# A change to a kernel

A Trainium2 kernel in raw Bass for eight cores. Each change is traced through the code before it is run; then its result is given, and at the end why.

## The inputs

From the reference program:

~~~python
D_MODEL = 1024
BATCH = 4
SEQ = 8192
DEPTH = 1
CHUNK = 64
MIX_WIDTH = D_MODEL
CONV_WIDTH = MIX_WIDTH // 2
CONV_GROUPS = 8
CONV_K = 3
GMLP_WIDTH = MIX_WIDTH - CONV_WIDTH
GMLP_HEADS = 8
GMLP_HEAD_DIM = GMLP_WIDTH // GMLP_HEADS
GMLP_BLOCK = 128
D_FF = 4 * D_MODEL
IN_PROJ = 3 * CONV_WIDTH + 2 * GMLP_WIDTH
EPS = 1e-6
kernel_name = "hybrid_conv_gmlp_parallel_block"
def setup_inputs(seed: int = 0) -> dict:
    key = jax.random.key(seed)
    ks = jax.random.split(key, 16)
    f32 = jnp.float32
    nrm = lambda k, shape, scale: (jax.random.normal(k, shape, f32) * scale)
    return {
        "x": jax.random.normal(ks[0], (BATCH, SEQ, D_MODEL), f32),
        "norm1_g": 1.0 + nrm(ks[1], (DEPTH, D_MODEL), 0.02),
        "w_in": nrm(ks[2], (DEPTH, D_MODEL, IN_PROJ), D_MODEL ** -0.5),
        "conv_w": nrm(ks[3], (DEPTH, CONV_WIDTH, CONV_K), CONV_K ** -0.5),
        "gmlp_ln_g": 1.0 + nrm(ks[4], (DEPTH, GMLP_WIDTH), 0.02),
        "gmlp_ln_b": nrm(ks[5], (DEPTH, GMLP_WIDTH), 0.02),
        "gmlp_ws": nrm(ks[6], (DEPTH, GMLP_HEADS, GMLP_BLOCK, GMLP_BLOCK), GMLP_BLOCK ** -0.5),
        "gmlp_bs": 1.0 + nrm(ks[7], (DEPTH, GMLP_HEADS, GMLP_BLOCK), 0.02),
        "out_norm_conv_g": 1.0 + nrm(ks[8], (DEPTH, CONV_WIDTH), 0.02),
        "out_norm_gmlp_g": 1.0 + nrm(ks[9], (DEPTH, GMLP_WIDTH), 0.02),
        "w_out": nrm(ks[10], (DEPTH, MIX_WIDTH, D_MODEL), MIX_WIDTH ** -0.5),
        "norm2_g": 1.0 + nrm(ks[11], (DEPTH, D_MODEL), 0.02),
        "w_up": nrm(ks[12], (DEPTH, D_MODEL, D_FF), D_MODEL ** -0.5),
        "w_down": nrm(ks[13], (DEPTH, D_FF, D_MODEL), D_FF ** -0.5),
        "final_g": 1.0 + nrm(ks[14], (D_MODEL,), 0.02),
    }
~~~

## The kernel

This version passes the check below. Parts that the changes do not touch are left out, as marked.

~~~python
import contextlib
import itertools
import numpy as np
import concourse.bass as bass
import concourse.mybir as mybir
from concourse.bass_utils import run_bass_kernel_spmd
F32 = mybir.dt.float32
BF16 = mybir.dt.bfloat16
ALU = mybir.AluOpType
AF = mybir.ActivationFunctionType
NCORES = 8
D = 1024
SEQ = 8192
BATCH = 4
TOK = SEQ * BATCH // NCORES
MT = 512
NMT = TOK // MT
NGRP = NMT // 2
EPS = 1e-6
NPRM = 52
HW = 32
HM = MT // 2
SB = 7
G1, G2, GF, GCONV, GGM, GLN, BLN, CW = 0, 8, 16, 24, 28, 32, 36, 40
class Queue:
    def __init__(self, e):
        self.e = e
        self.had = {}
    def wait_ge(self, sem, value):
        if value > self.had.get(id(sem), 0):
            self.e.wait_ge(sem, value)
            self.had[id(sem)] = value
def step(work, n=1):
    for _ in itertools.islice(work, n):
        pass
def sum_counts():
    order = [("ya", 0), ("yb", 0), ("n2", 0), ("n2", 1), ("n1", 2), ("fn", 0)]
    for g in range(1, NGRP):
        a, b = 2 * g, 2 * g + 1
        order += [("n1", b), ("ya", a), ("yb", a), ("ya", b), ("yb", b), ("n2", a), ("n2", b), ("fn", a - 1)]
        if g < NGRP - 1:
            order.append(("n1", a + 2))
        order.append(("fn", a))
    out, sq, ad = {}, 0, 0
    for i, key in enumerate(order):
        n = 4 if key[0][0] == "y" else 8
        out[key] = (i, sq, ad, n)
        sq, ad = sq + n, ad + n - 1
    return out
def root_counts():
    order = []
    for g in range(NGRP):
        a, b = 2 * g, 2 * g + 1
        order += [("ya", a), ("yb", a), ("ya", b), ("yb", b)]
        if g > 0:
            order.append(("fn", a - 1))
        order.append(("fn", a))
    order += [("t", 0), ("t", 1)]
    return {key: i for i, key in enumerate(order)}
def build_program():
    nc = bass.Bass("TRN2", target_bir_lowering=False)
    xT = nc.dram_tensor("xT", [NMT, 128, 8 * MT], F32, kind="ExternalInput").ap()
    xh = nc.dram_tensor("xh", [128, 8, HW], F32, kind="ExternalInput").ap()
    prm_d = nc.dram_tensor("prm", [128, NPRM], F32, kind="ExternalInput").ap()
    bsf_d = nc.dram_tensor("bsf", [128, 4, 128], F32, kind="ExternalInput").ap()
    wst_d = nc.dram_tensor("wst", [128, 8, 128], F32, kind="ExternalInput").ap()
    wv = nc.dram_tensor("wv", [128, 8, 512], F32, kind="ExternalInput").ap()
    w_in = nc.dram_tensor("w_in", [D, 2560], F32, kind="ExternalInput").ap()
    w_out = nc.dram_tensor("w_out", [D, D], F32, kind="ExternalInput").ap()
    w_up = nc.dram_tensor("w_up", [D, 4096], F32, kind="ExternalInput").ap()
    w_down = nc.dram_tensor("w_down", [4096, D], F32, kind="ExternalInput").ap()
    oT = nc.dram_tensor("oT", [NMT, 128, 8 * MT], F32, kind="ExternalOutput").ap()
    def cut(w):
        return w.rearrange("(k p) n -> p k n", p=128)
# ... lines 75 to 79 left out
    NPIECE = len(pieces)
    SUMS = sum_counts()
    ROOTS = root_counts()
    U = {}
    es = contextlib.ExitStack()
    with es:
        def sb(name, shape, dt):
            return es.enter_context(nc.sbuf_tensor(name, shape, dt))
        def sem(name):
            return es.enter_context(nc.semaphore(name))
        X = [sb(f"X{i}", [128, 8, MT], F32) for i in range(3)]
        HT = sb("HT", [128, 2, 8, MT], BF16)
        SQF = [sb(f"SQF{i}", [128, MT], F32) for i in range(2)]
        SACC = [sb(f"SACC{i}", [128, MT], F32) for i in range(2)]
        SSUM = [sb(f"SSUM{i}", [128, MT], BF16) for i in range(2)]
        RS = [sb(f"RS{i}", [128, MT], F32) for i in range(2)]
        RSF = [sb(f"RSF{i}", [128, MT], F32) for i in range(2)]
        R2 = [sb(f"R2{i}", [128, MT], F32) for i in range(2)]
        MS = [sb(f"MS{i}", [128, MT], F32) for i in range(2)]
        Z = [sb(f"Z{i}", [128, MT + 2], F32) for i in range(2)]
        ZT = sb("ZT", [128, 4, 2], F32)
        YA = sb("YA", [128, 4, MT], F32)
        YB = sb("YB", [128, 4, MT], F32)
        VH = sb("VH", [128, 4, MT], BF16)
        ATY = sb("ATY", [128, 16, MT], BF16)
        RL = [sb(f"RL{i}", [128, MT], F32) for i in range(4)]
        RING = [sb(f"RING{i}", [128, 8, 1024], BF16) for i in range(4)]
        PRM = sb("PRM", [128, NPRM], F32)
        BIAS = sb("BIAS", [128, 4, 128], F32)
        WST = sb("WST", [128, 8, 128], BF16)
        ONESD = sb("ONESD", [128, 128], BF16)
        ONESE = sb("ONESE", [128, 128], BF16)
        ONE1 = sb("ONE1", [128, 64], BF16)
        EPST = sb("EPST", [128, 1], F32)
        LNE = sb("LNE", [128, 2, 4], F32)
        LNS = sb("LNS", [128, 3, 4], F32)
        LNM = sb("LNM", [128, 4, 2], F32)
        BNS = sb("BNS", [128, 4, 6], F32)
        LNR = sb("LNR", [128, 4], F32)
        LNB = sb("LNB", [128, 4], F32)
        PS = [es.enter_context(nc.psum_tensor(f"PS{i}", [128, MT], F32)) for i in range(8)]
        XH = YB[:, 0, 0:8 * HW].rearrange("p (k j) -> p k j", k=8)
        RSH = YB[:, 1, 0:HW]
        CH = YB[:, 2, 0:4 * HW].rearrange("p (c j) -> p c j", c=4)
        ZH = YB[:, 3, 0:4 * HW].rearrange("p (c j) -> p c j", c=4)
        SQH = ATY[:, 0, 0:8 * HW].rearrange("p (k j) -> p k j", k=8)
        HH = ATY[:, 1, 0:8 * HW].rearrange("p (k j) -> p k j", k=8)
        WSF = [RSF[i][:, :].rearrange("p (h i) -> p h i", h=4) for i in range(2)]
        VS = VH[:].rearrange("p t (u j) -> p (t u) j", u=2)
# ... lines 129 to 139 left out
        s_wvl = [sem(f"wv_landed{j}") for j in range(4)]
        s_wv = sem("wv_cast")
        s_w = [sem(f"w_landed{i}") for i in range(NPIECE)]
        s_wvp = sem("wv_piece_landed")
        s_wq = {(i, q): sem(f"wq_landed{i}_{q}") for i in (0, 1, 2, 4) for q in range(4 if i in (1, 4) else 2)}
        s_hta = [sem(f"ht_by_act{h}") for h in range(2)]
        s_htd = sem("ht_by_dve")
        s_pq = sem("squares_for_pe")
        s_sp = sem("pe_square_read")
        s_sq = sem("squares")
        s_ad = sem("square_adds")
        s_ss = sem("ssum_copied")
        s_r2 = sem("r2_done")
        s_lns = sem("v_sums")
        s_lnm = sem("v_variance")
        s_lnr = sem("v_rstd")
        s_lnb = sem("v_bias")
        s_vh = sem("v_normed")
        s_hh = sem("halo_normed")
# ... lines 159 to 173 left out
        def pcol(base, k):
            return PRM[:, base + k:base + k + 1]
        def ybuf(m, which):
            if m < 2 and which == "b":
                return X[2][:, 4 * m:4 * m + 4, :]
            return YA if (m == 0 or (m > 1 and which == "a")) else YB
        def vhat(m):
            return VH if m % 2 == 0 else ATY[:, 12:16, :]
# ... lines 182 to 191 left out
        def x_value(m):
            return 16 * (m // 3 + 1)
        def yn_value(m, which, c):
            return 8 * (m // 2) + (4 if which == "b" else 0) + c + 1
        def at_value(m, p, fc):
            return 32 * (m // 2) + 8 * p + fc + 1
        def root_unused(q, i):
            for (k, m), j in ROOTS.items():
                if j == i - 2 and k == "fn":
                    q.wait_ge(s_fn, 8 * m + 8)
                elif j == i - 2 and k[0] == "y":
                    q.wait_ge(s_yn[m % 2], yn_value(m, k[1], 3))
        def group_of(i, g):
            return 16 * g if i in (0, 1, 2) else 16 * (g + 1)
        block = es.enter_context(nc.Block())
        @block.tensor
        def _(e):
            q = Queue(e)
            taken = [0] * 8
            turn = [0]
            def take(key, b=None):
                if b is None:
                    b = turn[0]
                    turn[0] = (b + 1) % 7
                n = taken[b]
                taken[b] += 1
                U[key] = (b, n + 1)
                if n:
                    q.wait_ge(free[b], n)
                return PS[b], full[b]
# ... lines 222 to 231 left out
            def wait_w(i, g, qs):
                if i in (0, 1, 2) and g == 0 or i == 4 and g > 0:
                    for j in qs:
                        q.wait_ge(s_wq[i, j], 16 * (g if i == 4 else 1))
                else:
                    q.wait_ge(s_w[i], group_of(i, g))
            def project(ps, done, w, rhs, ks, kn=8):
                for k in ks:
                    ins = e.matmul(ps, lhsT=w(k), rhs=rhs(k), start=k == 0, stop=k == kn - 1)
                if ks[-1] == kn - 1:
                    ins.then_inc(done, 1)
            def stat(key, m):
                i, _sq, ad, n = SUMS[key, m]
                ps, done = take((key, m), SB)
                q.wait_ge(s_ad, ad + n - 1)
                ones = ONESE if n == 4 else ONESD
                e.matmul(ps[:, :], lhsT=ones[:, :], rhs=SSUM[i % 2][:, :], start=True, stop=True).then_inc(done, 1)
            def stat_le(m):
                if m < 2:
                    q.wait_ge(s_ss, m + 1)
                    src = SSUM[m]
                else:
                    src = SSUM[SUMS["n1", m][0] % 2]
                ps, done = take(("le", m), SB)
                for t in range(4):
                    ins = e.matmul(ps[:, HW * t:HW * (t + 1)], lhsT=src[:, 128 * t:128 * (t + 1)],
                                   rhs=ONESD[:, 0:HW], start=True, stop=True)
                ins.then_inc(done, 1)
            def first_stat(m, c, ps):
                q.wait_ge(s_pq, 8 * m + c + 1)
                ins = e.matmul(ps[0][:, :], lhsT=ONESD[:, :], rhs=ATY[:, 2 + c, :], start=c == 0, stop=c == 7)
                if c < 7:
                    ins.then_inc(s_sp, 1)
                else:
                    ins.then_inc(ps[1], 1)
            def warm(n, b):
                for _ in range(n):
                    e.matmul(PS[b][:, 0:128], lhsT=ONESD[:, :], rhs=ONESD[:, :], start=True, stop=True)
            def v_tile(m, ts, between=None):
                g, hm = m // 2, m % 2
                for t in ts:
                    if between:
                        between(t)
                    ps, done = take(("v", m, t))
                    for k in range(8):
                        wait_ht(m, False, k)
                        if t == 0 and k == 0 and g > 0:
                            q.wait_ge(s_wvp, 16 * g)
                        ins = e.matmul(ps[:, :], lhsT=HT[:, hm, k, t * 128:(t + 1) * 128], rhs=RING[0][:, k, 512:1024],
                                       start=k == 0, stop=k == 7)
                    ins.then_inc(done, 1)
            def conv_part(m, c, which):
                g, hm = m // 2, m % 2
                slot, off, qq = {"C": (1, 512, 2 + c // 2), "X": (0, 0, c // 2), "B": (1, 0, c // 2)}[which]
                ps, done = take((which, m, c))
                wait_w(slot, g, (qq,))
                wait_ht(m, False, 7)
                project(ps[:, :], done, lambda k: RING[slot][:, k, off + c * 128:off + (c + 1) * 128],
                        lambda k: HT[:, hm, k, :], range(8))
# ... lines 291 to 302 left out
            def conv_pair(m, cs):
                for which in "XC":
                    for c in cs:
                        conv_part(m, c, which)
                if m == 0:
                    halo_z(cs[0] // 2)
                for c in cs:
                    conv_part(m, c, "B")
            def su(m, c):
                g, hm = m // 2, m % 2
                vh = vhat(m)
                ps, done = take(("S", m, c))
                q.wait_ge(s_vh, 4 * m + 4)
                q.wait_ge(s_wsr, 1)
                for t in range(4):
                    for hh in range(2):
                        h = 2 * c + hh
                        ins = e.matmul(ps[64 * hh:64 * hh + 64, t * 128:(t + 1) * 128], lhsT=vh[:, t, h * 64:(h + 1) * 64],
                                       rhs=WST[:, h, :], start=True, stop=True)
                ins.then_inc(done, 1)
                ps, done = take(("U", m, c))
                wait_w(2, g, (c // 2,))
                project(ps[:, :], done, lambda k: RING[2][:, k, c * 128:(c + 1) * 128], lambda k: HT[:, hm, k, :], range(8))
            def y_stat_pe(m, which):
                ps, done = take(("y" + which, m), SB)
                for c in range(4):
                    q.wait_ge(s_pq, 16 + (4 if which == "b" else 0) + c + 1)
                    ins = e.matmul(ps[:, :], lhsT=ONESE[:, :], rhs=VH[:, c, :], start=c == 0, stop=c == 3)
                ins.then_inc(done, 1)
            def out_part(m, dc, es_, ps, done):
                q.wait_ge(s_yn[m % 2], yn_value(m, "b" if es_[-1] > 3 else "a", 3))
                project(ps[:, :], done, lambda k: RING[3][:, k, dc * 128:(dc + 1) * 128],
                        lambda k: ATY[:, (m % 2) * 8 + k, :], es_)
            def out_proj(m, stats, early=0):
                wait_w(3, m // 2, ())
                split = [take(("out", m, dc)) for dc in range(early)]
                for dc in range(early):
                    out_part(m, dc, range(0, 4), *split[dc])
                for dc in range(8):
                    if dc in stats:
                        stats[dc]()
                    if dc < early:
                        out_part(m, dc, range(4, 8), *split[dc])
                    else:
                        out_part(m, dc, range(8), *take(("out", m, dc)))
            def up(m, p, stats=()):
                hm = m % 2
                for fc in range(8):
                    if fc in stats:
                        stats[fc]()
                    ps, done = take(("up", m, p, fc))
                    wait_w(4 + 2 * p, m // 2, range(4))
                    for k in range(8):
                        wait_ht(m, True, k)
                        ins = e.matmul(ps[:, :], lhsT=RING[(4 + 2 * p) % 4][:, k, fc * 128:(fc + 1) * 128],
                                       rhs=HT[:, hm, k, :], start=k == 0, stop=k == 7)
                    ins.then_inc(done, 1)
# ... lines 360 to 363 left out
                def part(dc, ks, ps, done):
                    q.wait_ge(s_at[hm], at_value(m, p, ks[-1]))
                    project(ps[:, :], done, lambda k: RING[slot][:, k, dc * 128:(dc + 1) * 128],
                            lambda k: ATY[:, hm * 8 + k, :], ks)
# ... lines 368 to 442 left out
                su(1, c)
            for g in range(NGRP):
                a, b = 2 * g, 2 * g + 1
                last = g == NGRP - 1
                if g > 0:
                    v_tile(a, range(4))
                    for c in range(4):
                        for which in "CXB":
                            conv_part(a, c, which)
                    for c in range(4):
                        su(a, c)
                    v_tile(b, range(4), lambda t: stat("n1", b) if t == 3 else None)
                    for c in range(4):
                        for which in "CXB":
                            conv_part(b, c, which)
                            if c == 0:
                                {"C": stat_le, "X": lambda m: stat("ya", a), "B": lambda m: stat("yb", a)}[which](b)
                    for c in range(4):
                        su(b, c)
                if g == 0:
                    out_proj(a, {1: lambda: y_stat_pe(b, "a"), 5: lambda: y_stat_pe(b, "b")}, 4)
                else:
                    out_proj(a, {4: lambda: stat("ya", b), 7: lambda: stat("yb", b)})
                out_proj(b, {}, 4)
                for p in range(4):
                    up(a, p, {1: lambda: stat("n2", a)} if p == 0 else {})
                    if p < 3:
                        if p == 0:
                            up(b, 0, {2: lambda: stat("n2", b)})
                        elif p == 1 and g > 0:
                            up(b, 1, {2: lambda: stat("fn", a - 1)})
                        else:
                            up(b, p)
# ... lines 476 to 488 left out
                def tail_part(dc, ks, ps, done):
                    q.wait_ge(s_at[1], at_value(b, 3, ks[-1]))
                    project(ps[:, 0:HM], done, lambda k: RING[slot][:, k, dc * 128:(dc + 1) * 128],
                            lambda k: ATY[:, 8 + k, lo:lo + HM], ks)
# ... lines 493 to 510 left out
        def _(e):
            q = Queue(e)
            own = [0]
            def mark(ins):
                ins.then_inc(s_dv, 1)
                own[0] += 1
                return own[0]
            def landed(key):
                b, n = U[key]
                q.wait_ge(full[b], n)
                return PS[b], free[b]
            def read_before(key):
                b, n = U[key]
                q.wait_ge(free[b], n)
            def adds(key, m):
                i, sq, ad, n = SUMS[key, m]
                acc = SACC[i % 2]
                for c in range(1, n):
                    q.wait_ge(s_sq, sq + c + 1)
                    j = ad + c - 1
                    if c > 1:
                        q.wait_ge(s_ad, j)
                    if c < n - 1:
                        dst = acc
                    else:
                        dst = SSUM[i % 2]
                        before = [k for k, v in SUMS.items() if v[0] == i - 2]
                        for k in before:
                            b, u = U[("le", k[1]) if k[0] == "n1" else k]
                            q.wait_ge(full[b], u)
                        if i < 2:
                            b, u = U["le", i]
                            q.wait_ge(full[b], u)
                    e.tensor_tensor(out=dst[:, :], in0=acc[:, :], in1=SQF[j % 2][:, :], op=ALU.add).then_inc(s_ad, 1)
                    yield
            def y_root(m, which):
                ps, done = landed(("y" + which, m))
                r = RS[ROOTS["y" + which, m] % 2]
                root_unused(q, ROOTS["y" + which, m])
                e.scalar_tensor_tensor(out=r[:, :], in0=MS[m % 2][:, :], scalar=EPS, in1=ps[:, :], op0=ALU.mult,
                                       op1=ALU.add).then_inc(done, 1)
            def y_scale(m, which):
                src = ybuf(m, which)
                gb, eb = (GCONV, 0) if which == "a" else (GGM, 4)
                i = ROOTS["y" + which, m]
                for c in range(4):
                    q.wait_ge(s_rs, i + 1)
                    e.scalar_tensor_tensor(out=ATY[:, (m % 2) * 8 + eb + c, :], in0=src[:, c, :], scalar=pcol(gb, c),
                                           in1=RS[i % 2][:, :], op0=ALU.mult, op1=ALU.mult).then_inc(s_yn[m % 2], 1)
                    yield
            def final_scale(m):
                i = ROOTS["fn", m]
                for k in range(8):
                    q.wait_ge(s_rs, i + 1)
                    e.scalar_tensor_tensor(out=X[m % 3][:, k, :], in0=X[m % 3][:, k, :], scalar=pcol(GF, k),
                                           in1=RS[i % 2][:, :], op0=ALU.mult, op1=ALU.mult).then_inc(s_fn, 1)
                    yield
            def ln_eps(m):
                ps, done = landed(("le", m))
                v = ps[:, 0:4 * HW].rearrange("p (t j) -> p t j", t=4)
                if m > 1:
                    q.wait_ge(s_lnm, 2 * (m - 2) + 2)
                e.tensor_scalar(out=LNE[:, m % 2, :], in0=v[:, :, 0], scalar1=8.0 * EPS if m < 2 else EPS,
                                scalar2=EPS * EPS, op0=ALU.mult, op1=ALU.add).then_inc(done, 1)
            def v_variance_sums(m, u):
                ts = slice(2 * u, 2 * u + 2)
                q.wait_ge(s_lns, 8 * (m - 2) + 4 * u + 4)
                q.wait_ge(s_lnb, 2 * m - 2 + u + 1)
                w = mark(e.tensor_scalar(out=LNM[:, ts, 0], in0=LNS[:, 0, ts], scalar1=1.0 / 512.0, scalar2=None,
                                         op0=ALU.mult))
                q.wait_ge(s_dv, w)
                w = mark(e.tensor_tensor(out=LNS[:, 2, ts], in0=LNM[:, ts, 0], in1=LNM[:, ts, 0], op=ALU.mult))
                q.wait_ge(s_dv, w)
                mark(e.scalar_tensor_tensor(out=LNM[:, ts, 1], in0=LNS[:, 1, ts], scalar=1.0 / 512.0,
                                            in1=LNS[:, 2, ts], op0=ALU.mult, op1=ALU.subtract))
            def v_variance(m, u):
                ts = slice(2 * u, 2 * u + 2)
                q.wait_ge(s_dv, own[0])
                read_before(("le", m))
                e.tensor_tensor(out=LNM[:, ts, 1], in0=LNM[:, ts, 1], in1=LNE[:, m % 2, ts],
                                op=ALU.add).then_inc(s_lnm, 1)
            def v_bias(m, u):
                ts = slice(2 * u, 2 * u + 2)
                q.wait_ge(s_lnr, 2 * m + u + 1)
                e.scalar_tensor_tensor(out=LNB[:, ts], in0=LNM[:, ts, 0], scalar=-1.0, in1=LNR[:, ts], op0=ALU.mult,
                                       op1=ALU.mult).then_inc(s_lnb, 1)
            def v_bn(m, t):
                ps, done = landed(("v", m, t))
                if m > 0:
                    q.wait_ge(s_dv, own[0])
                w = mark(e.bn_stats(out=BNS[:, t, :], in_=ps[:, :]))
                return w
            def v_bn2(m, t, w):
                q.wait_ge(s_dv, w)
                if m > 0:
                    q.wait_ge(s_lnb, t // 2 + 1)
                mark(e.bn_aggr(out=LNM[:, t, :], in_=BNS[:, t, :]))
# ... lines 608 to 612 left out
            def take_rl():
                i = rl[0]
                rl[0] = (i + 1) % 4
                if i in rl_read:
                    read_before(rl_read[i])
                return i
            def conv_c(m, c):
                i = take_rl()
                rl_read[i] = ("X", m, c)
                ps, done = landed(("C", m, c))
                q.wait_ge(s_r2, m + 1)
                e.tensor_tensor(out=RL[i][:, :], in0=ps[:, :], in1=R2[m % 2][:, :], op=ALU.mult).then_inc(done, 1)
                return i
# ... lines 626 to 636 left out
            def conv_join(m, c, z):
                zb = Z[z % 2]
                q.wait_ge(s_dv, tail_of[c])
                w = mark(e.tensor_copy(out=zb[:, 0:2], in_=ZT[:, c, :]))
                q.wait_ge(s_dv, w)
                read_before(("X", m, c))
                tail_of[c] = mark(e.tensor_copy(out=ZT[:, c, :], in_=zb[:, MT:MT + 2]))
                return w
# ... lines 645 to 654 left out
            def conv_b(m, c, w):
                y = ybuf(m, "a")
                ps, done = landed(("B", m, c))
                q.wait_ge(s_dv, w)
                e.tensor_tensor(out=y[:, c, :], in0=ps[:, :], in1=y[:, c, :], op=ALU.mult).then_inc(done, 1)
            def conv(m, behind):
                z = w = 0
                for c in range(4):
                    i = conv_c(m, c)
                    z1 = conv_x(m, c, i)
                    w1 = conv_join(m, c, z1)
                    if c > 0:
                        conv_b(m, c - 1, conv_taps(m, c - 1, z, w))
                    z, w = z1, w1
                    behind(c)
                conv_b(m, 3, conv_taps(m, 3, z, w))
            def conv_pair(m, cs, work=(), n=0):
# ... lines 672 to 687 left out
                for c, w in zip(cs, ww):
                    conv_b(m, c, w)
            def su(m, c, work=(), n=0):
                i = take_rl()
                rl_read[i] = ("U", m, c)
                y = ybuf(m, "b")
                ps, done = landed(("S", m, c))
                bias = BIAS[:, c, :].unsqueeze(1).broadcast_to([128, 4, 128])
                e.scalar_tensor_tensor(out=RL[i][:, :].rearrange("p (t i) -> p t i", t=4),
                                       in0=ps[:, :].rearrange("p (t i) -> p t i", t=4), scalar=pcol(GLN, c), in1=bias,
                                       op0=ALU.mult, op1=ALU.add).then_inc(done, 1)
                step(work, n and 1)
                ps, done = landed(("U", m, c))
                read_before(("S", m, c))
                e.tensor_tensor(out=y[:, c, :], in0=ps[:, :], in1=RL[i][:, :], op=ALU.mult).then_inc(done, 1)
                step(work, n - 1 if n else 0)
            added = {}
            def add_x(key, m, dc):
                ps, done = landed(key)
                if (m, dc) in added:
                    read_before(added[m, dc])
                added[m, dc] = key
                e.tensor_tensor(out=X[m % 3][:, dc, :], in0=ps[:, :], in1=X[m % 3][:, dc, :], op=ALU.add).then_inc(done, 1)
            def out_proj(m, work, n):
                for dc in range(8):
                    add_x(("out", m, dc), m, dc)
                    step(work, n)
            ups = [0]
            def up(m, p, work=(), skip=0):
                hm = m % 2
                for fc in range(8):
                    r = ups[0]
                    ups[0] += 1
                    if r >= 4:
                        was = relu_order[r - 4]
                        q.wait_ge(s_at[was[0] % 2], at_value(*was))
                    relu_order.append((m, p, fc))
                    if r % 4 in rl_read:
                        read_before(rl_read.pop(r % 4))
                    ps, done = landed(("up", m, p, fc))
                    q.wait_ge(s_rsf, m + 1)
                    e.scalar_tensor_tensor(out=RL[r % 4][:, :], in0=ps[:, :], scalar=0.0, in1=RSF[hm][:, :], op0=ALU.max,
                                           op1=ALU.mult).then_inc(done, 1)
                    if fc >= skip:
                        step(work)
            relu_order = []
            def down(m, p, work=(), skip=0):
                for dc in range(8):
                    add_x(("dn", m, p, dc), m, dc)
                    if dc >= skip:
                        step(work)
# ... lines 739 to 743 left out
            def cast_wv(k):
                q.wait_ge(s_wvl[k // 2], 16)
                e.tensor_copy(out=RING[0][:, k, 512:1024], in_=X[2][:, k, :]).then_inc(s_wv, 1)
            def gain(m, k):
                q.wait_ge(s_x[m][k // 2], 16)
                e.tensor_scalar(out=HT[:, m, k, :], in0=X[m][:, k, :], scalar1=pcol(G1, k), scalar2=None,
                                op0=ALU.mult).then_inc(s_htd, 1)
# ... lines 751 to 780 left out
            def halo(k):
                q.wait_ge(s_hr, 1)
                e.scalar_tensor_tensor(out=HH[:, k, :], in0=XH[:, k, :], scalar=pcol(G1, k), in1=RSH, op0=ALU.mult,
                                       op1=ALU.mult).then_inc(s_hh, 1)
# ... lines 785 to 848 left out
            for g in range(NGRP):
                a, b = 2 * g, 2 * g + 1
                last = g == NGRP - 1
                if g > 0:
                    v_variance_sums(a, 0)
                    v_variance(a, 0)
                    v_bias(a, 0)
                    v_variance_sums(a, 1)
                    v_variance(a, 1)
                    v_bias(a, 1)
                    n1b = adds("n1", b)
                    conv(a, lambda c: step(n1b, 1 if c > 0 else 0))
                    for c in range(4):
                        su(a, c, n1b, 1)
                    step(n1b, 8)
                    step(adds("ya", a), 3)
                    work = adds("yb", a)
                    step(work, 2)
                    ln_eps(b)
                    v_variance_sums(b, 0)
                    v_variance(b, 0)
                    step(work, 1)
                    y_root(a, "a")
                    scale_a, scale_b = y_scale(a, "a"), y_scale(a, "b")
                    step(scale_a, 2)
                    v_bias(b, 0)
                    step(scale_a, 2)
                    v_variance_sums(b, 1)
                    v_variance(b, 1)
                    v_bias(b, 1)
                    def behind(c):
                        if c == 0:
                            y_root(a, "b")
                        else:
                            step(scale_b, 1 if c < 3 else 2)
                    conv(b, behind)
                    for c in range(4):
                        su(b, c)
                    step(adds("ya", b), 3)
                work = adds("yb", b) if g > 0 else iter(())
                add_x(("out", a, 0), a, 0)
                step(work, 1)
                add_x(("out", a, 1), a, 1)
                step(work, 2)
                add_x(("out", a, 2), a, 2)
                y_root(b, "a")
                add_x(("out", a, 3), a, 3)
                work = y_scale(b, "a")
                add_x(("out", a, 4), a, 4)
# ... lines 898 to 952 left out
        def _(e):
            q = Queue(e)
            own = [0]
            def mark(ins):
                ins.then_inc(s_ac, 1)
                own[0] += 1
                return own[0]
            def landed(key):
                b, n = U[key]
                q.wait_ge(full[b], n)
                return PS[b], free[b]
            def read_before(key):
                b, n = U[key]
                q.wait_ge(free[b], n)
            def squares(key, m, src, made):
                i, sq, ad, n = SUMS[key, m]
                for c in range(n):
                    made(c)
                    if c == 0:
                        dst = SACC[i % 2]
                        before = [v for v in SUMS.values() if v[0] == i - 2]
                        for v in before:
                            q.wait_ge(s_ad, v[2] + v[3] - 1)
                    else:
                        j = ad + c - 1
                        dst = SQF[j % 2]
                        if j > 1:
                            q.wait_ge(s_ad, j - 1)
                    e.activation(out=dst[:, :], in_=src[:, c, :], func=AF.Square).then_inc(s_sq, 1)
                    yield
            def y_squares(m, which):
                return squares("y" + which, m, ybuf(m, which),
                               lambda c: read_before(("B" if which == "a" else "U", m, c)))
            def x_landed(m):
                return lambda c: q.wait_ge(s_x[m % 3][c // 2], x_value(m))
            def n1_root(m):
                hm = m % 2
                ps, done = landed(("n1", m))
                w = mark(e.activation(out=R2[hm][:, :], in_=ps[:, :], func=AF.Ln, bias=EPST[:, :], scale=1.0))
                if m < 2:
                    e.activation(out=SSUM[m][:, :], in_=ps[:, :], func=AF.Identity).then_inc(s_ss, 1)
                e.activation(out=MS[hm][:, :], in_=ps[:, :], func=AF.Identity, bias=EPST[:, :], scale=1.0).then_inc(done, 1)
                q.wait_ge(s_ac, w)
                e.activation(out=R2[hm][:, :], in_=R2[hm][:, :], func=AF.Exp, scale=-1.0).then_inc(s_r2, 1)
            def y_root(m, which):
                r = RS[ROOTS["y" + which, m] % 2]
                read_before(("y" + which, m))
                w = mark(e.activation(out=r[:, :], in_=r[:, :], func=AF.Ln))
                q.wait_ge(s_ac, w)
                e.activation(out=r[:, :], in_=r[:, :], func=AF.Exp, scale=-0.5).then_inc(s_rs, 1)
            def fn_root(m):
                i = ROOTS["fn", m]
                r = RS[i % 2]
                root_unused(q, i)
                ps, done = landed(("fn", m))
                e.activation(out=r[:, :], in_=ps[:, :], func=AF.Ln, bias=EPST[:, :], scale=1.0).then_inc(done, 1)
                read_before(("fn", m))
                e.activation(out=r[:, :], in_=r[:, :], func=AF.Exp, scale=-0.5).then_inc(s_rs, 1)
            def n2_root(m):
                r = RSF[m % 2]
                ps, done = landed(("n2", m))
                e.activation(out=r[:, :], in_=ps[:, :], func=AF.Ln, bias=EPST[:, :], scale=1.0).then_inc(done, 1)
                read_before(("n2", m))
                e.activation(out=r[:, :], in_=r[:, :], func=AF.Exp, scale=-0.5).then_inc(s_rsf, 1)
            def gain(m, base, k):
                e.activation(out=HT[:, m % 2, k, :], in_=X[m % 3][:, k, :], func=AF.Identity,
                             scale=pcol(base, k)).then_inc(s_hta[m % 2], 1)
            def gains1(m):
                for k in range(8):
                    q.wait_ge(s_x[m % 3][k // 2], x_value(m))
                    landed(("up", m - 2, 3, 7))
                    gain(m, G1, k)
                    yield
            def gains2(m):
                for k in range(8):
                    landed(("U", m, 3))
                    read_before(("out", m, k))
                    gain(m, G2, k)
                    yield
            def v_root(m, u):
                ts = slice(2 * u, 2 * u + 2)
                q.wait_ge(s_lnm, 2 * m + u + 1)
                w = mark(e.activation(out=LNR[:, ts], in_=LNM[:, ts, 1], func=AF.Ln))
                q.wait_ge(s_ac, w)
                e.activation(out=LNR[:, ts], in_=LNR[:, ts], func=AF.Exp, scale=-0.5).then_inc(s_lnr, 1)
            def v_norm(m, t):
                ps, done = landed(("v", m, t))
                q.wait_ge(s_lnb, 2 * m + t // 2 + 1)
                vn[0] += 1
                w = 4 * m + t + 1
                ins = e.activation(out=vhat(m)[:, t, :], in_=ps[:, :], func=AF.Identity, bias=LNB[:, t:t + 1],
                                   scale=LNR[:, t:t + 1])
                ins.then_inc(done, 1)
            vn = [0]
            def v_done():
                e.activation(out=LNS[:, 2, 0:1], in_=EPST[:, :], func=AF.Identity).then_inc(s_vh, 4)
            def v_sums(m, t):
                ps, done = landed(("v", m, t))
                vh = vhat(m)
                if t == 0:
                    q.wait_ge(s_lnm, 2 * m)
                w = e.activation(out=vh[:, t, :], in_=ps[:, :], func=AF.Identity, accum_out=LNS[:, 0, t:t + 1])
                w.then_inc(s_lns, 1)
                q.wait_ge(s_lns, 8 * (m - 2) + 2 * t + 1)
                w = e.activation(out=vh[:, t, :], in_=ps[:, :], func=AF.Square, accum_out=LNS[:, 1, t:t + 1])
                w.then_inc(s_lns, 1)
            def tap(m, c):
                read_before(("X", m, c))
                if m > 1:
                    q.wait_ge(s_yn[(m - 1) % 2], yn_value(m - 1, "a", c))
                e.activation(out=ybuf(m, "a")[:, c, :], in_=Z[zs[0] % 2][:, 2:2 + MT], func=AF.Identity,
                             scale=pcol(CW, 3 * c + 2)).then_inc(s_tap, 1)
                zs[0] += 1
            zs = [0]
            ups = [0]
            def relu2(m, p, work=(), n=0, roots=None):
                hm = m % 2
                for fc in range(8):
# ... lines 1071 to 1077 left out
                    else:
                        landed(("out", m, 7))
                    e.activation(out=ATY[:, hm * 8 + fc, :], in_=RL[r % 4][:, :], func=AF.Square).then_inc(s_at[hm], 1)
                    step(work, n)
            for j in range(4):
                e.dma_start(out=X[2][:, 2 * j:2 * j + 2, :], in_=wv[:, 2 * j:2 * j + 2, :]).then_inc(s_wvl[j], 16)
            q.wait_ge(s_cst, 1)
            e.activation(out=LNB[:, 0:1], in_=EPST[:, :], func=AF.Ln).then_inc(s_eps, 1)
            q.wait_ge(s_prm, 16)
            def sq_pe(m, c):
                if m == 1:
                    if c < 7:
                        q.wait_ge(s_sp, c + 1)
                    else:
                        landed(("n1", 0))
                e.activation(out=ATY[:, 2 + c, :], in_=X[m][:, c, :], func=AF.Square).then_inc(s_pq, 1)
            for j in range(4):
                q.wait_ge(s_x[0][j], 16)
# ... lines 1096 to 1098 left out
            q.wait_ge(s_xh, 16)
            e.activation(out=SQH, in_=XH, func=AF.Square).then_inc(s_hq, 1)
            for c in range(2):
                q.wait_ge(s_x[1][c // 2], 16)
# ... lines 1103 to 1109 left out
            ps, done = landed(("hn",))
            e.activation(out=RSH, in_=ps[:, 0:HW], func=AF.Ln, bias=EPST[:, :], scale=1.0).then_inc(done, 1)
            read_before(("hn",))
            e.activation(out=RSH, in_=RSH, func=AF.Exp, scale=-0.5).then_inc(s_hr, 1)
            v_norm(0, 0)
            v_norm(0, 1)
# ... lines 1116 to 1125 left out
            def halo_c(hc):
                ps, done = landed(("hz", hc))
                v = ps[:, 0:4 * HW].rearrange("p (c j) -> p c j", c=2)
                e.activation(out=CH[:, 2 * hc:2 * hc + 2, :], in_=v[:, :, 0:HW], func=AF.Identity).then_inc(s_ch, 1)
            tap(0, 0)
            halo_c(0)
# ... lines 1132 to 1140 left out
            def y_sq_pe(which, c):
                read_before(("B" if which == "a" else "U", 1, c))
                if which == "a":
                    landed(("S", 0, 3))
                else:
                    landed(("ya", 1))
                e.activation(out=VH[:, c, :], in_=ybuf(1, which)[:, c, :], func=AF.Square).then_inc(s_pq, 1)
            yb0 = y_squares(0, "b")
            step(yb0, 4)
# ... lines 1150 to 1152 left out
            tap(1, 2)
            tap(1, 3)
            y_root(0, "b")
            y_sq_pe("a", 2)
            y_sq_pe("a", 3)
            for g in range(NGRP):
                a, b = 2 * g, 2 * g + 1
                last = g == NGRP - 1
                if g > 0:
                    for t in range(4):
                        v_sums(a, t)
                    v_root(a, 0)
                    v_norm(a, 0)
                    v_norm(a, 1)
                    v_root(a, 1)
                    v_norm(a, 2)
                    v_norm(a, 3)
                    v_done()
                    w1 = gains1(b)
                    w2 = squares("n1", b, X[b % 3], x_landed(b))
                    for c in range(4):
                        tap(a, c)
                        step(w1, 2)
                        step(w2, 2)
                    step(y_squares(a, "a"), 4)
                    n1_root(b)
                    step(y_squares(a, "b"), 4)
                    v_sums(b, 0)
                    v_sums(b, 1)
                    y_root(a, "a")
                    v_root(b, 0)
                    v_sums(b, 2)
                    v_sums(b, 3)
                    v_norm(b, 0)
                    v_norm(b, 1)
                    v_root(b, 1)
                    v_norm(b, 2)
                    v_norm(b, 3)
                    v_done()
                    tap(b, 0)
                    y_root(a, "b")
                    tap(b, 1)
                    tap(b, 2)
                    tap(b, 3)
                    step(y_squares(b, "a"), 4)
                    step(y_squares(b, "b"), 4)
                    w1 = gains2(a)
                    step(w1, 1)
                    y_root(b, "a")
                    step(w1, 3)
                    y_root(b, "b")
                else:
                    w1 = gains2(a)
                    step(w1, 1)
                    y_root(b, "a")
# ... lines 1208 to 1242 left out
            for hf in range(2):
                lo, hi = hf * HM, (hf + 1) * HM
                for dc in range(8):
                    read_before(("tl", hf, dc))
                    if hf == 1:
                        if dc < 7:
                            q.wait_ge(s_sp, 7 + 7 + dc + 1)
                        else:
                            landed(("ts", 0))
                    e.activation(out=VS[:, dc, :], in_=X[b % 3][:, dc, lo:hi], func=AF.Square).then_inc(s_ts, 1)
                i = ROOTS["t", hf]
                root_unused(q, i)
                ps, done = landed(("ts", hf))
                e.activation(out=RS[i % 2][:, 0:HM], in_=ps[:, 0:HM], func=AF.Ln, bias=EPST[:, :], scale=1.0).then_inc(done, 1)
                read_before(("ts", hf))
                e.activation(out=RS[i % 2][:, 0:HM], in_=RS[i % 2][:, 0:HM], func=AF.Exp, scale=-0.5).then_inc(s_rs, 1)
        @block.gpsimd
        def _(e):
            q = Queue(e)
            def consumed(key):
                b, n = U[key]
                q.wait_ge(full[b], n)
# ... lines 1265 to 1282 left out
            def quarter(i, j):
                e.dma_start(out=RING[i % 4][:, :, 256 * j:256 * (j + 1)],
                            in_=pieces[i][:, :, 256 * j:256 * (j + 1)]).then_inc(s_wq[i, j], 16)
            def whole(i, g):
                slot_free(i, g)
                if i == 0:
                    e.dma_start(out=RING[0][:, :, 512:1024], in_=wv).then_inc(s_wvp, 16)
                    e.dma_start(out=RING[0][:, :, 0:512], in_=wx).then_inc(s_w[0], 16)
                    return
                n = 512 if i == 2 else 1024
                e.dma_start(out=RING[i % 4][:, :, 0:n], in_=pieces[i]).then_inc(s_w[i], 16)
# ... lines 1294 to 1325 left out
        def _(e):
            q = Queue(e)
            def load_x(m):
                xb = m % 3
                for j in range(4):
                    if m > 2:
                        q.wait_ge(s_st[xb][j], 16 * (m // 3))
                    src = xT[m, :, 2 * MT * j:2 * MT * (j + 1)].rearrange("p (k t) -> p k t", k=2)
                    e.dma_start(out=X[xb][:, 2 * j:2 * j + 2, :], in_=src).then_inc(s_x[xb][j], 16)
            def store_x(m):
                dst = oT[m].rearrange("p (k t) -> p k t", k=8)
                for j in range(4):
                    q.wait_ge(s_fn, 8 * m + 2 * j + 2)
                    e.dma_start(out=dst[:, 2 * j:2 * j + 2, :], in_=X[m % 3][:, 2 * j:2 * j + 2, :]).then_inc(s_st[m % 3][j], 16)
            src = xT[0].rearrange("p (k t) -> p k t", k=8)
            for j in range(4):
                e.dma_start(out=X[0][:, 2 * j:2 * j + 2, :], in_=src[:, 2 * j:2 * j + 2, :]).then_inc(s_x[0][j], 16)
                if j == 0:
                    e.dma_start(out=PRM[:, :], in_=prm_d).then_inc(s_prm, 16)
# ... lines 1345 to 1378 left out
_CACHE = {}
# ... lines 1380 to 1383 left out
    def cols(v, n):
        return f(v).reshape(n, 128).T
# ... lines 1386 to 1433 left out
~~~

## The check

Each version is built for the chip and then run in the instruction-level simulator with its race detector on. The run must end, and the outputs must be finite and agree with the reference within bounds. A version can fail by a data race, a semaphore race, a deadlock, NaN or inf, wrong values, a read of memory that it has not written, or a refusal by the build. The simulator fills memory that was never written with NaN and refuses most reads of bytes that still belong to an earlier tile.

## Change 1, to the kernel above

~~~diff
--- before.py
+++ after.py
@@ -41,11 +41,11 @@
         if g < NGRP - 1:
             order.append(("n1", a + 2))
         order.append(("fn", a))
-    out, sq, ad = {}, 0, 0
+    out, ad = {}, 0
     for i, key in enumerate(order):
         n = 4 if key[0][0] == "y" else 8
-        out[key] = (i, sq, ad, n)
-        sq, ad = sq + n, ad + n - 1
+        out[key] = (i, ad, n)
+        ad += n - 1
     return out
 def root_counts():
     order = []
@@ -146,6 +146,7 @@
         s_htd = sem("ht_by_dve")
         s_pq = sem("squares_for_pe")
         s_sp = sem("pe_square_read")
+        s_sf = sem("first_squares")
         s_sq = sem("squares")
         s_ad = sem("square_adds")
         s_ss = sem("ssum_copied")
@@ -241,7 +242,7 @@
                 if ks[-1] == kn - 1:
                     ins.then_inc(done, 1)
             def stat(key, m):
-                i, _sq, ad, n = SUMS[key, m]
+                i, ad, n = SUMS[key, m]
                 ps, done = take((key, m), SB)
                 q.wait_ge(s_ad, ad + n - 1)
                 ones = ONESE if n == 4 else ONESD
@@ -449,20 +450,23 @@
                     for c in range(4):
                         for which in "CXB":
                             conv_part(a, c, which)
+                    stat("n1", b)
                     for c in range(4):
+                        if c == 2:
+                            stat_le(b)
                         su(a, c)
-                    v_tile(b, range(4), lambda t: stat("n1", b) if t == 3 else None)
+                    v_tile(b, range(4), lambda t: stat("ya", a) if t == 2 else None)
                     for c in range(4):
                         for which in "CXB":
                             conv_part(b, c, which)
-                            if c == 0:
-                                {"C": stat_le, "X": lambda m: stat("ya", a), "B": lambda m: stat("yb", a)}[which](b)
+                            if c == 0 and which == "C":
+                                stat("yb", a)
                     for c in range(4):
                         su(b, c)
                 if g == 0:
                     out_proj(a, {1: lambda: y_stat_pe(b, "a"), 5: lambda: y_stat_pe(b, "b")}, 4)
                 else:
-                    out_proj(a, {4: lambda: stat("ya", b), 7: lambda: stat("yb", b)})
+                    out_proj(a, {2: lambda: stat("ya", b), 5: lambda: stat("yb", b)})
                 out_proj(b, {}, 4)
                 for p in range(4):
                     up(a, p, {1: lambda: stat("n2", a)} if p == 0 else {})
@@ -523,11 +527,13 @@
                 b, n = U[key]
                 q.wait_ge(free[b], n)
             def adds(key, m):
-                i, sq, ad, n = SUMS[key, m]
+                i, ad, n = SUMS[key, m]
                 acc = SACC[i % 2]
                 for c in range(1, n):
-                    q.wait_ge(s_sq, sq + c + 1)
                     j = ad + c - 1
+                    if c == 1:
+                        q.wait_ge(s_sf, i + 1)
+                    q.wait_ge(s_sq, j + 1)
                     if c > 1:
                         q.wait_ge(s_ad, j)
                     if c < n - 1:
@@ -856,19 +862,17 @@
                     v_variance_sums(a, 1)
                     v_variance(a, 1)
                     v_bias(a, 1)
-                    n1b = adds("n1", b)
-                    conv(a, lambda c: step(n1b, 1 if c > 0 else 0))
+                    work = itertools.chain(adds("n1", b), adds("ya", a), adds("yb", a))
+                    step(work, 1)
+                    conv(a, lambda c: step(work, 2))
                     for c in range(4):
-                        su(a, c, n1b, 1)
-                    step(n1b, 8)
-                    step(adds("ya", a), 3)
-                    work = adds("yb", a)
-                    step(work, 2)
-                    ln_eps(b)
+                        su(a, c, work, 1)
+                        if c == 2:
+                            ln_eps(b)
+                    step(work, 9)
+                    y_root(a, "a")
                     v_variance_sums(b, 0)
                     v_variance(b, 0)
-                    step(work, 1)
-                    y_root(a, "a")
                     scale_a, scale_b = y_scale(a, "a"), y_scale(a, "b")
                     step(scale_a, 2)
                     v_bias(b, 0)
@@ -876,16 +880,19 @@
                     v_variance_sums(b, 1)
                     v_variance(b, 1)
                     v_bias(b, 1)
+                    work = itertools.chain(adds("ya", b), adds("yb", b))
                     def behind(c):
                         if c == 0:
                             y_root(a, "b")
+                        elif c < 3:
+                            step(scale_b, 2)
                         else:
-                            step(scale_b, 1 if c < 3 else 2)
+                            step(work, 1)
                     conv(b, behind)
                     for c in range(4):
-                        su(b, c)
-                    step(adds("ya", b), 3)
-                work = adds("yb", b) if g > 0 else iter(())
+                        su(b, c, work, 1 if c > 0 else 0)
+                if g == 0:
+                    work = iter(())
                 add_x(("out", a, 0), a, 0)
                 step(work, 1)
                 add_x(("out", a, 1), a, 1)
@@ -965,20 +972,22 @@
                 b, n = U[key]
                 q.wait_ge(free[b], n)
             def squares(key, m, src, made):
-                i, sq, ad, n = SUMS[key, m]
+                i, ad, n = SUMS[key, m]
                 for c in range(n):
                     made(c)
                     if c == 0:
                         dst = SACC[i % 2]
                         before = [v for v in SUMS.values() if v[0] == i - 2]
                         for v in before:
-                            q.wait_ge(s_ad, v[2] + v[3] - 1)
+                            q.wait_ge(s_ad, v[1] + v[2] - 1)
+                        done = s_sf
                     else:
                         j = ad + c - 1
                         dst = SQF[j % 2]
                         if j > 1:
                             q.wait_ge(s_ad, j - 1)
-                    e.activation(out=dst[:, :], in_=src[:, c, :], func=AF.Square).then_inc(s_sq, 1)
+                        done = s_sq
+                    e.activation(out=dst[:, :], in_=src[:, c, :], func=AF.Square).then_inc(done, 1)
                     yield
             def y_squares(m, which):
                 return squares("y" + which, m, ybuf(m, which),
@@ -1159,26 +1168,42 @@
                 a, b = 2 * g, 2 * g + 1
                 last = g == NGRP - 1
                 if g > 0:
-                    for t in range(4):
-                        v_sums(a, t)
+                    w1 = gains1(b)
+                    w2 = squares("n1", b, X[b % 3], x_landed(b))
+                    step(w1, 2)
+                    step(w2, 2)
+                    v_sums(a, 0)
+                    v_sums(a, 1)
+                    step(w1, 2)
+                    step(w2, 1)
+                    v_sums(a, 2)
                     v_root(a, 0)
+                    v_sums(a, 3)
                     v_norm(a, 0)
                     v_norm(a, 1)
+                    tap(a, 0)
                     v_root(a, 1)
+                    step(w1, 2)
+                    step(w2, 1)
                     v_norm(a, 2)
                     v_norm(a, 3)
                     v_done()
-                    w1 = gains1(b)
-                    w2 = squares("n1", b, X[b % 3], x_landed(b))
-                    for c in range(4):
-                        tap(a, c)
-                        step(w1, 2)
-                        step(w2, 2)
-                    step(y_squares(a, "a"), 4)
+                    tap(a, 1)
+                    step(w1, 2)
+                    step(w2, 4)
+                    tap(a, 2)
+                    ya, yb = y_squares(a, "a"), y_squares(a, "b")
+                    step(ya, 2)
+                    tap(a, 3)
                     n1_root(b)
-                    step(y_squares(a, "b"), 4)
+                    step(ya, 1)
+                    step(yb, 1)
+                    step(ya, 1)
+                    step(yb, 1)
                     v_sums(b, 0)
+                    step(yb, 1)
                     v_sums(b, 1)
+                    step(yb, 1)
                     y_root(a, "a")
                     v_root(b, 0)
                     v_sums(b, 2)
@@ -1186,16 +1211,21 @@
                     v_norm(b, 0)
                     v_norm(b, 1)
                     v_root(b, 1)
+                    tap(b, 0)
+                    y_root(a, "b")
                     v_norm(b, 2)
                     v_norm(b, 3)
                     v_done()
-                    tap(b, 0)
-                    y_root(a, "b")
+                    ya, yb = y_squares(b, "a"), y_squares(b, "b")
+                    step(ya, 1)
                     tap(b, 1)
                     tap(b, 2)
+                    step(ya, 1)
                     tap(b, 3)
-                    step(y_squares(b, "a"), 4)
-                    step(y_squares(b, "b"), 4)
+                    step(ya, 1)
+                    step(yb, 1)
+                    step(ya, 1)
+                    step(yb, 3)
                     w1 = gains2(a)
                     step(w1, 1)
                     y_root(b, "a")
~~~

### Trace

1. The diff, in order.
   - `sum_counts`: tuples become `(i, ad, n)`, and the square count is dropped.
   - One new semaphore, `s_sf`.
   - PE: `stat` unpacks three values. `stat("n1", b)` moves before `su(a, ·)`, `stat_le(b)` before `su(a, 2)`, `stat("ya", a)` into `v_tile(b)` at t == 2, and `stat("yb", a)` after the first "C" of b. The `out_proj(a)` stats move from 4, 7 to 2, 5. All use bank 7 (`SB`).
   - DVE: `adds` waits on `s_sf` once and then on `s_sq` at `j + 1`. The adds become a chained `work`, and `ln_eps(b)` and `y_root(a, "a")` move.
   - ACT: `squares` marks c == 0 on `s_sf` and the rest on `s_sq`. The group body for g > 0 is reordered: `gains1`, `squares`, `v_sums`, `v_root`, `v_norm`, `tap`, `n1_root` and `y_squares`.

2. The new counts. `SUMS` order starts ya0, yb0, n2 0, n2 1, n1 2, fn 0, with n = 4, 4, 8, 8, 8, 8. So ad = 0, 3, 6, 13, 20, 27, and n1 3 has i = 6, ad = 34. Square c ≥ 1 has j = ad + c − 1 and is the (j+1)-th increment of `s_sq`, provided the non-first squares run in `SUMS` order. The interleaved calls give ya c0, c1, c2, then yb c0, ya c3, yb c1, c2, c3. The non-first squares are therefore ya 1, 2, 3, yb 1, 2, 3, and the first squares are ya, yb. Both sequences keep order. `v[1] + v[2] - 1` equals the old `v[2] + v[3] - 1`. Could an SQF slot be overwritten early? Square j waits `s_ad` ≥ j − 1, so add j − 2, the last reader of `SQF[j % 2]`, has finished.

3. PE's order in bank 7. The old order is n1 b, le b, ya a, yb a, ya b, yb b, and the new order is the same. Only the positions among the other banks' matmuls move, and those banks rotate by `turn`, which an explicit `b` does not touch. The take numbers in `U` are unchanged.

4. Moving `gains1(b)` to the front. `gain(b, G1, k)` writes `HT[:, 1, k, :]`, and `landed(("up", m - 2, 3, 7))` waits until PE has finished the last up matmul that reads that half. PE's up pass of the previous group precedes its `v_tile(a)`, so neither an overlap nor a cycle comes from these lines. `squares("n1", b)` at c = 0, g = 1 uses `SACC[0]` and waits for sum i = 4 (n1 2), that is `s_ad` ≥ 27. At c = 1, j = 34 waits for 33, and at c = 2 it waits for 34. All of these are adds of sums listed before n1 3, and their DVE calls are on lines left out.

5. The ACT sequence at g = 1, a = 2, b = 3. The printed order is: `v_sums(a, 0)`, `v_sums(a, 1)`, gains and one square, `v_sums(a, 2)`, `v_root(a, 0)`, `v_sums(a, 3)`, `v_norm(a, 0)`, `v_norm(a, 1)`, `tap(a, 0)`, `v_root(a, 1)`.
   - `v_root(2, 0)` waits `s_lnm` ≥ 2·2 + 0 + 1 = 5. DVE's `v_variance(2, 0)` supplies it after `s_lns` ≥ 4, which `v_sums` of t = 0 and 1 has already given.
   - `v_root(2, 0)` raises `s_lnr` to 5, since m = 0 and 1 account for two increments each.
   - `v_norm(2, 0)` and `v_norm(2, 1)` wait `s_lnb` ≥ 2·2 + 0 + 1 = 5, which DVE's `v_bias(2, 0)` supplies.

6. Can `tap(a, 0)` proceed in its new place, ahead of `v_root(a, 1)`? It begins with `read_before(("X", m, c))`, a wait on `free[b]` for the take of ("X", 2, 0). That PSUM tile is the input of the convolution on DVE. `tap` then reads `Z`, which the convolution fills. The body of `conv_x` is left out, but its call is printed: `z1 = conv_x(m, c, i)` inside `conv`, reached for m = a at `conv(a, lambda c: step(work, 2))`. The printed DVE lines of the group contain no earlier call for m = a.

7. What DVE must pass before `conv(a, ...)`. The lines are `v_variance_sums(a, 0)`, `v_variance(a, 0)`, `v_bias(a, 0)`, `v_variance_sums(a, 1)`, `v_variance(a, 1)`, `v_bias(a, 1)`, `step(work, 1)`, `conv(a, ...)`.
   - `v_variance_sums(2, 1)` needs `s_lns` ≥ 8. ACT's `v_sums` of t = 2 and 3 come before the tap, so it passes.
   - `v_variance(2, 1)` raises `s_lnm` to 6.
   - `v_bias(2, 1)` executes `q.wait_ge(s_lnr, 2 * m + u + 1)`, which is `s_lnr` ≥ 6.

8. Who gives the sixth increment of `s_lnr`? The printed increment is the Exp at the end of `v_root`, and for this half that is `v_root(2, 1)`. ACT issues it after `tap(2, 0)`. The Trainium skill says the ScalarE and VectorE queues are strict FIFO, so `v_root(2, 1)` cannot slip past a tap whose wait is unmet. Could the `Queue` class drop either wait? It drops only values which that same engine has already waited for. DVE's last `s_lnr` wait was for 5, so 6 is emitted. The take number of ("X", 2, 0) exceeds every earlier take in that bank, so ACT's wait on `free` is emitted too.

9. The loop is closed. ACT at `tap(2, 0)` waits for DVE's `conv_x(2, 0)`. DVE at `v_bias(2, 1)` waits for ACT's `v_root(2, 1)`, which stands behind the tap. PE can finish the X matmul, but that raises `full`, not `free`. In the version before, all of ACT's `v_root` and `v_norm` calls for a preceded `tap(a, 0)`, and the DVE text for those steps is unchanged by the diff. With NMT = 8 and NGRP = 4, the body for g = 1 does run.

10. Remaining places, briefly. For b, `tap(b, 0)` now stands after `v_root(b, 1)`, and DVE's `v_bias(b, 1)` needs only that root, so the same cycle does not form there. In `conv(a)`, `behind(3)` adds ya c = 1 and 2. These need `conv_b` of 0 to 2, which DVE has issued by then, and ACT's `n1_root(b)`, which needs n1's seven adds, complete at `behind(2)`. That order is feasible. `ln_eps(b)` follows `su(a, 2)`, and PE's `stat_le(b)` precedes that `su`.

11. Weighing. The count changes and the bank 7 order hold up. The accesses ahead of the stall in group 1 are ordered by the waits of steps 4 and 5, so no race is seen to come first. The cycle of step 9 depends on no timing: it is met on every schedule at the first group with g > 0. The forecast is a deadlock between ACT and DVE, with PE stalling behind them.

Verdict before the run: it deadlocks (chance of passing: 3 in 100).

### Result

The version deadlocked.

~~~text
DeadlockException: Deadlock detected!
simulate(): machine quiescent with 5 timeline(s) still parked — deadlock:
  Core 0: DVE waits for ACT, ACT waits for DVE.
  Core 0: DVE is stuck at I-8644 (EventSemaphore, just before kernel.py:601): v_rstd (Sem191) is 5 and must be >= 6. ACT I-11715 (Activation, kernel.py:1046) would add 1, but comes 5 instructions after I-11710, where ACT is stuck; 10 more instructions would add to it.
  Core 0: ACT is stuck at I-11710 (EventSemaphore, just before kernel.py:1072): ps_free1 (Sem109) is 28 and must be >= 29. DVE I-8654 (TensorTensor, kernel.py:641) would add 1, but comes 10 instructions after I-8644, where DVE is stuck; 82 more instructions would add to it.
  Core 0: PL is stuck at I-13121 (EventSemaphore, just before kernel.py:1314): ps_full6 (Sem106) is 28 and must be >= 33. PE I-2279 (Matmult, kernel.py:241) would add 1, but comes 17 instructions after I-2262, where PE is stuck; 81 more instructions would add to it.
  Core 0: SP is stuck at I-13243 (EventSemaphore, just before kernel.py:1369): final_scaled (Sem206) is 8 and must be >= 10. DVE I-9185 (TensorScalarPtr, kernel.py:571) would add 1, but comes 541 instructions after I-8644, where DVE is stuck; 47 more instructions would add to it.
  Core 0: PE is stuck at I-2262 (EventSemaphore, just before kernel.py:241): ps_free5 (Sem113) is 27 and must be >= 28. ACT I-11722 (Activation, kernel.py:1052) would add 1, but comes 12 instructions after I-11710, where ACT is stuck; 83 more instructions would add to it.
~~~

## Trying a fix

Step 9 found it: DVE wants `v_rstd` 6 from ACT's `v_root(2, 1)`, while ACT's `tap(2, 0)` wants `ps_free1` 29 from `conv_x`. The root must precede the tap. The same slip stands in `su(a, c, work, 1)`: its add precedes the U read on which ACT's yb squares wait.

~~~diff
--- before.py
+++ after.py
@@ -867,7 +867,8 @@
                     conv(a, lambda c: step(work, 2))
                     for c in range(4):
-                        su(a, c, work, 1)
+                        su(a, c)
                         if c == 2:
                             ln_eps(b)
+                        step(work, 1)
                     step(work, 9)
                     y_root(a, "a")
@@ -1182,6 +1183,6 @@
                     v_norm(a, 0)
                     v_norm(a, 1)
+                    v_root(a, 1)
                     tap(a, 0)
-                    v_root(a, 1)
                     step(w1, 2)
                     step(w2, 1)
~~~

`v_root(a, 1)` now needs only `v_sums`, so DVE reaches `conv_x` and frees the tap. Nine adds precede `su(a, 0)`. The next, ya 3, follows U 0, which ACT's yb square 0 needs before ya square 3; yb adds 1 to 3 follow U 1 to 3. No count changes. PE reaches `v_tile(b)` tiles 0 and 1 without those yb adds, and `ln_eps(b)` frees bank 7. Left-out waits remain the risk, so a pass is likely. Chance of passing: 87 in 100.

The patched version passed the check.

The run confirms that the two hunks together pass the check; the patched version was not run on a chip. They cure the fault. The `su` hunk, untested alone, gives up adds between the S and U reads of `su(a, c)`; reordering ACT's squares and delaying yb's first add is another place to mend. "`v_root(a, 1)` now needs only `v_sums`" is false: it waits `s_lnm` ≥ 6 from `v_variance(a, 1)`. `conv_x` as the source is an inference about left-out lines: the message names a DVE TensorTensor, and not the function that issues it.

## Why change 1 failed

The deciding rule is in-order issue: a wait can be met only by work that the other engine reaches without anything queued behind that wait. The Trainium skill gives ScalarE and VectorE strict FIFO queues, so a chip would hang too. Before the change both `v_root` calls for a stood ahead of its first tap.

The second cycle comes from the code and no run showed it. A stepped generator's wait belongs to the place where it is stepped: `su` steps `work` between its S and U reads, so an add there must not need a square that waits for that U read or is queued behind such a wait. Before the change ACT made all four ya squares ahead of yb's, and DVE added ya and yb only after the last `su(a, c)`.

The trace in hindsight. The forecast was right, and by the real cause. Steps 6 to 9 decided it, and the message confirms 5 against 6 and the parked PE. Step 6 rests on the unprinted `conv_x`; the result settles that a DVE TensorTensor frees that bank.

Step 10 followed the adds only as far as `behind(3)` and did not walk those in `su(a, c, work, 1)`, so it missed the later cycle between ya's third add and yb square 0, and the one at `su(a, 1)`. The patched version has neither cycle; since its hunks ran only together, the runs do not show the second cycle by itself.

To carry over. When in-order engine streams that wait on each other are interleaved anew, check for each moved instruction that its wait is met by work the other engine can reach without anything now queued behind it; continue past the first cycle, through each stepped generator.
